# A change to a kernel

A Trainium2 kernel in Tile. Each change is traced through the code before it is run; then its result is given, and at the end why.

## The inputs

From the reference program:

~~~python
D_MODEL = 1024
BATCH = 1
SEQ = 256
DEPTH = 2
N_BRANCH = 4
MIX_W = D_MODEL // N_BRANCH
HEAD_DIM = 64
CONV_A_K = 31
NA_HEADS = MIX_W // HEAD_DIM
NA_ROWS = 8
NA_COLS = 16
GRID_W = 64
DIL_HEADS = MIX_W // HEAD_DIM
DIL_PAIRS = ((128, 1), (512, 4), (2048, 16))
SWA_Q_HEADS = MIX_W // HEAD_DIM
SWA_KV_HEADS = SWA_Q_HEADS // 2
SWA_WINDOW = 128
Q_BLOCK = 128
ROPE_THETA = 500000.0
ROPE_DIMS = HEAD_DIM // 4
D_FF = 2816
FFN_CONV_K = 3
EPS = 1e-6
NEG_INF = -1e30
IN_SIZES = (
    N_BRANCH * D_MODEL,
    2 * MIX_W,
    3 * NA_HEADS * HEAD_DIM,
    3 * DIL_HEADS * HEAD_DIM,
    SWA_Q_HEADS * HEAD_DIM,
    2 * SWA_KV_HEADS * HEAD_DIM,
)
N_IN = sum(IN_SIZES)
IN_SPLITS = [int(s) for s in np.cumsum(IN_SIZES)[:-1]]
CTX_LEN = 256
N_MOD = 9
D_MIX = 1024
F_GROUPS = 4
F_GROUP_DIM = 64
F_W = F_GROUPS * F_GROUP_DIM
CONV_HEADS = 4
CONV_HEAD_DIM = 64
CONV_W = CONV_HEADS * CONV_HEAD_DIM
CONV_K = 3
MLA_HEADS = 8
QK_NOPE = 64
QK_ROPE = 32
V_DIM = 64
OFF_F = 0
def setup_inputs(seed=0):
    out = dict(first_inputs(seed))
    for name, value in second_inputs(seed + 1).items():
        if name != "x":
            out[name + "_2"] = value
    return out
def setup_inputs(seed=0):
    import zlib
    import numpy as np
    out = dict(_drawn_inputs(seed))
    spreads = {}
    factors = {'g_mix': 3.826,
     'gate_b': 8.0,
     'a_conv_b': 5.487,
     'a_ln_g': 4.441,
     'a_ln_b': 8.0,
     'na_qn': 8.0,
     'na_kn': 8.0,
     'na_rpb': 3.624,
     'dil_qn': 8.0,
     'dil_kn': 8.0,
     'swa_qn': 8.0,
     'swa_kn': 8.0,
     'swa_sink': 8.0,
     'g_ffn': 2.687,
     'ffn_conv_b': 5.36,
     'ctx_2': 5.291,
     'ffn1_norm_2': 8.0,
     'mix_norm_2': 7.998,
     'q_norm_2': 64.0,
     'w_uq_2': 2.941,
     'kv_norm_2': 64.0,
     'ffn2_norm_2': 64.0,
     'final_norm_2': 8.162}
    for name, (base, spread) in spreads.items():
        noise = np.random.default_rng([zlib.crc32(name.encode()), seed]).standard_normal(out[name].shape)
        drawn = base * np.exp(spread * noise) if base else spread * noise
        out[name] = __import__('jax').numpy.asarray(drawn.astype(out[name].dtype))
    for name, factor in factors.items():
        out[name] = (out[name] * factor).astype(out[name].dtype)
    return out
~~~

## The kernel

This version passes the check below. Parts that the changes do not touch are left out, as marked.

~~~python
import math
from contextlib import ExitStack
import numpy as np
import concourse.bass as bass
import concourse.tile as tile
from concourse import mybir
from concourse.masks import make_identity
F32 = mybir.dt.float32
F32R = mybir.dt.float32r
BF16 = mybir.dt.bfloat16
AF = mybir.ActivationFunctionType
ALU = mybir.AluOpType
AX = mybir.AxisListType
P = 128
D = 1024
KD = 8
T = 256
DFF = 2816
KF = DFF // P
HF = KF // 2
LAYERS = 2
NU = 2
CHUNKS = ((0, 8), (8, 15), (15, 22))
EPS = 1e-6
NEG = -1e30
ATT_SCALE = 96.0 ** -0.5
_C1 = {}
_C2 = {}
def _columns(table, widths):
    o = 0
    for name, n in widths:
        table[name] = (o, n)
        o += n
    return o
# ... lines 35 to 37 left out
NF = 176
# ... lines 39 to 41 left out
def _cols(v):
    return v.reshape(-1, P).T
def _wtiles(w, cols):
    k, n = w.shape
    return w.reshape(k // P, P, n // cols, cols).transpose(2, 1, 0, 3)
def _qk_gain(g, rope):
    a = np.array(g, np.float32)
    if rope:
        a[:16] = 1.0
    return np.concatenate([a, a])
# ... lines 52 to 67 left out
    def ups(wu):
        pairs = wu.reshape(LAYERS, D, 2, KF, P).transpose(0, 1, 3, 2, 4).reshape(LAYERS, D, 2 * DFF)
        return np.stack([_wtiles(pairs[l], P) for l in range(LAYERS)])
    def downs(wd):
        return wd.reshape(LAYERS, 2, HF, P, KD, P).transpose(0, 1, 4, 3, 2, 5)
    o["w1u"] = ups(f["w_up"])
    o["w1d"] = downs(f["w_down"])
    def downs2(wd):
        return wd.reshape(LAYERS, KF, P, KD, P).transpose(0, 3, 2, 1, 4)
# ... lines 77 to 97 left out
    def put(t, table, name, l, v):
        s, n = table[name]
        t[l, :, s:s + n] = v
# ... lines 101 to 170 left out
class Net:
    def __init__(self, tc, ctx, aps, out):
        self.tc, self.nc, self.ctx, self.a, self.out = tc, tc.nc, ctx, aps, out
        pool = lambda name, bufs=1, **kw: ctx.enter_context(tc.tile_pool(name=name, bufs=bufs, **kw))
        self.const = pool("const")
        self.big = pool("big")
        self.psum = pool("psum", 8, space=bass.MemoryType.PSUM)
        self.mods = []
        self.hold = -1
        self.p_second = None
        self.nid = 0
        self.phase = ""
        self.gt = {}
    def nm(self, s):
        self.nid += 1
        return f"{self.phase}{s}{self.nid}"
    def t(self, tag, shape, bufs, dt=F32, pool=None):
        return (pool or self.big).tile(shape, dt, tag=tag, bufs=bufs, name=self.nm(tag))
    def ps(self, tag="ps", bufs=4):
        return self.psum.tile([P, 512], F32, tag=tag, bufs=bufs, name=self.nm(tag))
    def psc(self):
        return self.ps("sc", 2)
    def ptp(self):
        return self.ps("tp", 2)
    def f1(self):
        return self.t("f1", [P, 256], 4)
    def nq(self):
        return self.t("nq", [P, 256], 2)
    def f2(self):
        if self.p_second:
            return self.t("f2", [P, 512], 3, pool=self.p_second)
        return self.t("f2", [P, 512], 4, pool=self.p_first)
    def r4(self, *shape, more=False):
        if more:
            x = self.t("r4b", [P, 1028], 8, F32R, pool=self.p_second)
        else:
            x = self.t("r4", [P, 1028], 15, F32R)
        n = 1
        for v in shape:
            n *= v
        x = x[:, :n]
        if shape:
            names = "abcd"[:len(shape)]
            x = x.rearrange(f"p ({' '.join(names)}) -> p {' '.join(names)}",
                            **{n: s for n, s in zip(names[1:], shape[1:])})
        return x
    def raw(self, src):
        a, b = src.shape[1:]
        x = self.t("raw", [P, 1024], 4)[:, :a * b].rearrange("p (a b) -> p a b", a=a)
        self.nc.sync.dma_start(x, src)
        return x
    def weights(self, src, raw=None):
        a, b = src.shape[1:]
        x = self.raw(src) if raw is None else raw
        hi = self.t("whi", [P, 1024], 4, F32R)[:, :a * b].rearrange("p (a b) -> p a b", a=a)
        lo = self.t("wlo", [P, 1024], 4, F32R)[:, :a * b].rearrange("p (a b) -> p a b", a=a)
        if self.hold == 0:
            with self.tc.issue_after(self.root[0].ins), self.tc.issue_after(self.root[1].ins):
                self.split = self.parts(hi, lo, x)[1]
        else:
            self.split = self.parts(hi, lo, x)[1]
        self.hold -= 1
        return hi, lo
    def weights_half(self, src):
        x = self.raw(src)
        w = self.t("wm", [P, D], 2, F32R).rearrange("p (h a b) -> p h a b", h=2, a=4)
        self.parts(w[:, 0], w[:, 1], x)
        return w[:, 0], w[:, 1]
    def parts(self, hi, lo, src):
        act = self.nc.scalar.copy(hi, src)
        return act, self.nc.vector.tensor_tensor(lo, src, hi, ALU.subtract)
    def mm3(self, ps, L, R, st, sp, skip=False):
        mm = self.nc.tensor.matmul
        mm(ps, L[0], R[0], start=st, stop=False, skip_group_check=skip)
        mm(ps, L[0], R[1], start=False, stop=False, skip_group_check=skip)
        mm(ps, L[1], R[0], start=False, stop=sp, skip_group_check=skip)
# ... lines 247 to 259 left out
    def norm_fin(self, st, w=256, f=1.0):
        nc = self.nc
        ps = self.ptp()[:, :w]
        nc.tensor.matmul(ps, self.ones, st["S"], start=True, stop=False)
        nc.tensor.matmul(ps, self.ones, st["q"], start=False, stop=True)
        return self.rsqrt(ps, w, f)
# ... lines 266 to 279 left out
    def setup(self):
        nc, c = self.nc, self.const
        self.ident = c.tile([P, P], F32, name="ident")
        make_identity(nc, self.ident)
        self.ones = c.tile([P, P], F32, name="ones")
        nc.vector.memset(self.ones, 1.0 / D)
        self.eps_sq = c.tile([P, 1], F32, name="eps_sq")
        nc.vector.memset(self.eps_sq, 1.0 / EPS ** 2)
        self.eps = c.tile([P, 1], F32, name="eps")
        nc.scalar.activation(self.eps, self.eps_sq, AF.Abs_reciprocal_sqrt)
        self.xs = c.tile([P, KD, T], F32, name="xs")
        gx = c.tile([P, 32], F32, name="gx")
# ... lines 292 to 322 left out
        self.M = [[[c.tile([P, 24], F32, name=f"M{l}{s}{i}") for i in range(3)] for s in range(2)] for l in range(LAYERS)]
        self.A, self.B, self.G = {}, {}, {}
    def setup_later(self):
# ... lines 326 to 329 left out
        self.pf = c.tile([P, LAYERS, NF], F32, name="pf")
        nc.sync.dma_start(self.pf, p1[:, :, 0:NF])
        self.p2 = c.tile([P, LAYERS, N2], F32, name="p2")
        nc.sync.dma_start(self.p2, self.a["p2"].rearrange("l p n -> p l n"))
        self.cond = c.tile([P, 2, D], F32, name="cond")
# ... lines 335 to 352 left out
    def ctx_root(self):
        st = {}
        for i in range(2):
            x = self.raw(self.a["cT"][:, 4 * i:4 * i + 4, :])
            for j in range(4):
                self.norm_add(st, 4 * i + j, KD, x[:, j, :])
        self.Rc = self.t("Rc", [P, T], 1, pool=self.const)
        self.nc.vector.tensor_copy(self.Rc, self.norm_fin(st))
    def warm(self, after):
        x = self.t("warm", [P, 1], 2, pool=self.const)
        with self.tc.issue_after(after.ins):
            self.nc.scalar.activation(x, self.eps_sq, AF.Abs_reciprocal_sqrt)
        self.eps = x
    def c1(self, l, name, i, n=1):
        o = _C1[name][0] + i
        return self.pf[:, l, o:o + n] if o < NF else self.p1[:, l, o - NF:o - NF + n]
    def c2(self, l, name, i, n=1):
        o, _ = _C2[name]
        return self.p2[:, l, o + i:o + i + n]
    def queue_mods(self):
        for l in range(LAYERS):
            for step in range(3):
                for j in range(24):
                    for s in range(1 if l == 1 and 24 * step + j >= 40 else 2):
                        self.mods.append((l, step, j, s))
    def mod_step(self, n, upto=(LAYERS,)):
        nc = self.nc
        with self.tc.issue_after(self.split.ins):
            while n and self.mods and self.mods[0] < upto:
                n -= 1
                l, step, j, s = self.mods.pop(0)
                if s == 0:
                    self.wm = self.t("wm", [P, D], 2)
                    nc.sync.dma_start(self.wm, self.a["wm"][l, 24 * step + j])
                junk = self.t("junk", [P, D], 1, BF16)
                nc.vector.scalar_tensor_tensor(junk, self.wm, 1.0, self.cond[:, s, :], ALU.mult, ALU.mult,
                                               accum_out=self.M[l][s][step][:, j:j + 1])
    def mod_in(self, l, step):
# ... lines 391 to 393 left out
        for s in range(2):
# ... lines 395 to 397 left out
            M = self.M[l][s][step]
            nc.vector.tensor_tensor(self.BB[:, :, s], M[:, 0:8], self.c2(l, "b_mod", 24 * step, 8), ALU.add)
            A = self.t("MA", [P, 8], 4, pool=self.p_second)
# ... lines 401 to 403 left out
    def mod_out(self, l, step):
        nc = self.nc
        self.mod_step(999, (l, step, 24))
        for s in range(2):
            if s == 1 and l == 1 and step >= 1:
                continue
            G = self.t("MG", [P, 8], 4, pool=self.p_second)
            nc.vector.tensor_tensor(G, self.M[l][s][step][:, 16:24], self.c2(l, "b_mod", 24 * step + 16, 8), ALU.add)
            if step != 1:
                nc.vector.tensor_scalar(G, G, 0.5, None, ALU.mult)
            self.G[s] = G
    def mod_gate(self, l, step, d):
        self.mod_step(999, (l, step, 17 + d))
        if d == 0:
            for s in range(2):
                self.G[s] = self.t("MG", [P, 8], 4, pool=self.p_second)
        for s in range(2):
            self.nc.vector.tensor_scalar(self.G[s][:, d:d + 1], self.M[l][s][step][:, 16 + d:17 + d],
                                         self.c2(l, "b_mod", 24 * step + 16 + d), 0.5, ALU.add, ALU.mult)
    def h1(self, gain, R):
        nc = self.nc
        for k in range(KD):
            if k % 2 == 0:
                pair = self.r4(2, 2, T)
            f = self.f1()
            nc.vector.scalar_tensor_tensor(f, self.xs[:, k, :], gain[:, k:k + 1], R, ALU.mult, ALU.mult)
            self.parts(pair[:, k % 2, 0, :], pair[:, k % 2, 1, :], f)
            yield pair[:, k % 2, 0, :], pair[:, k % 2, 1, :]
    def add_x(self, st, d, ps, f=1.0):
        last = self.nc.vector.scalar_tensor_tensor(self.xs[:, d, :], ps, f, self.xs[:, d, :], ALU.mult, ALU.add)
        self.norm_add(st, d, KD, self.xs[:, d, :])
        if self.gain is not None:
            self.gained(d)
        return last
    def gained(self, d):
        if d == 0:
            self.pre = []
        if d % 2 == 0:
            self.pair = self.r4(2, 2, T)
        hi, lo = self.pair[:, d % 2, 0, :], self.pair[:, d % 2, 1, :]
        g = self.gain[:, d:d + 1]
        self.nc.scalar.activation(hi, self.xs[:, d, :], AF.Copy, scale=g)
        self.nc.vector.scalar_tensor_tensor(lo, self.xs[:, d, :], g, hi, ALU.mult, ALU.subtract)
        self.pre.append((hi, lo))
    def mix1(self, l, R):
        nc, a = self.nc, self.a
        big = self.p_first
# ... lines 451 to 454 left out
        def rope_tables():
            if l == 0:
                self.rope1 = self.t("rope1", [P, 2, 2, 16], 1, pool=big)
                nc.sync.dma_start(self.rope1, a["rope1"])
            g16 = self.f2()[:, :448].rearrange("p (a b c) -> p a b c", a=2, b=14)
            nc.sync.dma_start(g16, a["g16"][l])
            for tt in range(2):
                for cs in range(2):
                    nc.vector.tensor_tensor(rt[:, tt, cs], g16[:, cs],
                                            self.rope1[:, tt, cs, :].unsqueeze(1).to_broadcast([P, 14, 16]), ALU.mult)
        self.phase = "qkv"
        QK = [[self.t("gt", [P, 4 * T], 4, pool=big)[:, :n].rearrange("p (a b) -> p a b", b=64) for n in (1024, 384)]
              for _ in range(2)]
        V = [self.t("V1", [P, 640], 2, pool=big) for _ in range(2)]
# ... lines 469 to 493 left out
        def to_heads(i):
            self.phase = "tr"
            ps = self.ptp()[:, :T]
            for tt in range(2):
                x = QK[tt][i // 8][:, 2 * (i % 8):2 * (i % 8) + 2, :].rearrange("p a b -> p (a b)")
                nc.tensor.transpose(ps[:, tt * P:tt * P + P], x, self.ident)
            g = self.c1(l, "qkg", i)
            hi, lo = pairs[i // 2][:, i % 2, 0, :], pairs[i // 2][:, i % 2, 1, :]
            nc.scalar.activation(hi, ps, AF.Copy, scale=g)
            nc.vector.scalar_tensor_tensor(lo, ps, g, hi, ALU.mult, ALU.subtract)
            qkT[i] = (hi, lo)
# ... lines 505 to 507 left out
        for c in range(4):
# ... lines 509 to 513 left out
            for q in range(4):
                W = first[q] if q < len(first) else self.weights(a["w1q"][l, c, q])
# ... lines 516 to 555 left out
        Y = {}
# ... lines 557 to 567 left out
        def work(k):
            if 0 <= k < len(heads):
                next(heads[k])
        def more(n):
            for _ in range(n):
                if fill:
                    fill.pop(0)()
                if conv:
                    with self.tc.issue_after(self.split.ins):
                        next(conv, None)
        for slot in range(len(heads) + 2):
# ... lines 579 to 614 left out
    def load_next(self):
        self.first = [self.weights(x) for x in self.next]
    def norm_end(self, st, cols=False):
        self.hold = 0
        R = self.norm_fin(st)
        if cols:
            root = self.root
            self.cols = self.token_root(st)
            self.root = root
        return R
    def token_root(self, st):
        nc = self.nc
        ps = self.ptp()[:, :2]
        for tt in range(2):
            c = slice(tt * P, tt * P + P)
            nc.tensor.matmul(ps[:, tt:tt + 1], st["S"][:, c], self.ones[:, 0:1], start=True, stop=False)
            nc.tensor.matmul(ps[:, tt:tt + 1], st["q"][:, c], self.ones[:, 0:1], start=False, stop=True)
        return self.rsqrt(ps, 2)
    def times(self, src, h, n=T, bank=None):
        W = src if isinstance(src, tuple) else self.weights(src)
        ps = (bank or self.ps)()[:, :n]
        for k in range(KD):
            self.mm3(ps, (W[0][:, k, :], W[1][:, k, :]), h[k], k == 0, k == KD - 1)
        return ps
# ... lines 639 to 655 left out
    def conv(self, l, us, Y):
# ... lines 657 to 687 left out
        R = self.rsqrt(ps, T, 4.0)
# ... lines 689 to 704 left out
    def heads1(self):
        yt = self.r4(2, 2, T)
        return [(yt[:, j, 0, :], yt[:, j, 1, :]) for j in range(2)], yt
    def attend1(self, l, kind, p, qkT, V, yt):
        nc = self.nc
        big = self.p_first
# ... lines 711 to 752 left out
        PT = self.t("r4", [P, 1028], 15)[:, :1024].rearrange("p (a b c) -> p a b c", a=2, b=2)
# ... lines 754 to 764 left out
        py = self.ptp()[:, :T]
# ... lines 766 to 773 left out
    def values(self, py, V, PT):
        n = len(V)
        for kt in range(n):
            for e in range(2):
                d = slice(64 * e, 64 * e + 64)
                self.nc.tensor.matmul(py[d, :], V[kt][:, d], PT[e][kt], start=kt == 0, stop=kt == n - 1)
    def gates(self, l, n, h):
        nc = self.nc
        def unit(d):
            self.phase = f"g{n}"
            if d % 4 == 0:
                self.gt[n, d // 4] = self.t("gt", [P, 4 * T], 4, pool=self.p_first).rearrange("p (a b) -> p a b", a=4)
            ps = self.times(self.a["w1g"][l, 8 * n + d], h)
            nc.scalar.activation(self.gt[n, d // 4][:, d % 4, :], ps, AF.Tanh, scale=0.5,
                                 bias=self.g["hb", l][:, 8 * n + d:8 * n + d + 1])
        return [lambda d=d: unit(d) for d in range(KD)]
    def branch(self, l, n, Y, mixed):
        nc = self.nc
        W = {}
        def unit(c, j):
# ... lines 794 to 805 left out
            else:
                tmp = self.f2().rearrange("p (a b) -> p a b", a=2)
                nc.vector.scalar_tensor_tensor(tmp, gt, 1.0, ps, ALU.add, ALU.mult)
                nc.vector.tensor_tensor(m, m, tmp, ALU.add)
        return [lambda c=c, j=j: unit(c, j) for c in range(2) for j in range(2)]
    def ffn1(self, l, R):
        nc, a = self.nc, self.a
# ... lines 813 to 816 left out
        W = self.weights(a["w1u"][l, 2])
# ... lines 818 to 820 left out
        for j in range(KF):
            if j % 2 == 0:
                pair = self.r4(2, 2, T)
            us = []
            for i in range(2):
                if j:
                    ps = self.times(W if 2 * j + i == 2 else a["w1u"][l, 2 * j + i], h)
                else:
                    ps = self.f1()
                    nc.vector.tensor_tensor(ps, first[i], R, ALU.mult)
                if l == 1 and j % 3 == 2 and i == 0:
                    self.mod_step(1, (0, 0, 16))
                c = KF * i + j
                u = self.f1()
                nc.scalar.activation(u, ps, AF.Identity, bias=self.c1(l, "fb", c), scale=self.c1(l, "fw", 44 + c))
                nc.vector.scalar_tensor_tensor(u[:, 1:T], ps[:, 0:T - 1], self.c1(l, "fw", c), u[:, 1:T],
                                               ALU.mult, ALU.add)
                nc.vector.scalar_tensor_tensor(u[:, 0:T - 1], ps[:, 1:T], self.c1(l, "fw", 88 + c), u[:, 0:T - 1],
                                               ALU.mult, ALU.add)
                us.append(u)
            s = self.f1()
            act = nc.scalar.activation(s, us[0], AF.Silu)
            if l == 0 and j == 8:
                with self.tc.issue_after(act.ins):
                    nc.scalar.activation(self.cond, self.cond, AF.Silu)
            nc.vector.tensor_tensor(s, s, us[1], ALU.mult)
            self.parts(pair[:, j % 2, 0, :], pair[:, j % 2, 1, :], s)
            g.append((pair[:, j % 2, 0, :], pair[:, j % 2, 1, :]))
        st = {}
        self.phase = "dn"
        for d in range(KD):
            if l == 1 and d == 5:
                self.mod_in(0, 0)
                for k in range(5):
                    self.ahead(0, k, 0)
            ps = self.ps()[:, :T]
            for half in range(2):
                for k0, k1 in ((0, 6), (6, 11)):
                    W = self.weights(a["w1d"][l, half, d, :, k0:k1, :])
                    if k0 == 0 and (l == 0 or d < 4):
                        self.mod_step(1, (0, 0, 16))
                    if l == 1 and d in (5, 6):
                        k = 4 * (d - 5) + 2 * half + (k0 > 0)
                        with self.tc.issue_after(self.split.ins):
                            self.ahead(1, k, 0)
                    for k in range(k0, k1):
                        kk = half * HF + k
                        self.mm3(ps, (W[0][:, k - k0, :], W[1][:, k - k0, :]), g[kk], kk == 0, kk == KF - 1)
            if d == KD - 1:
                self.load_next()
            self.add_x(st, d, ps)
            if l == 1 and d >= 5:
                self.ahead(0, d, 0)
            if d == 5:
                self.warm(st["sq"])
        return self.norm_end(st, l == 0)
    def h2(self, s, R, x, k):
        nc = self.nc
        X = (self.xs, self.cs)[s]
        c = slice(s * T, s * T + T)
        f = self.f1()
        nc.vector.scalar_tensor_tensor(f, X[:, k, :], self.A[s][:, k:k + 1], R, ALU.mult, ALU.mult)
        b = self.B[s][:, k:k + 1]
        nc.scalar.activation(x[:, 0, c], f, AF.Identity, bias=b)
        nc.vector.scalar_tensor_tensor(x[:, 1, c], f, b, x[:, 0, c], ALU.add, ALU.subtract)
    def streams(self, Rs, ss, xs, third):
        for s in ss:
            for k in range(KD):
                if k == 5 and s == 0:
                    W = self.weights(third)
                self.h2(s, Rs[s], xs[k], k)
        return W
    def ahead(self, s, d, n4):
        nc = self.nc
        if d == 0 and s == 0:
            self.pre2 = {}
        if d not in self.pre2:
            x = self.r4(1028, more=d >= n4)
            self.pre2[d] = [[x[:, o:o + n] for o in (b, b + n)] for b, n in ((0, T + 2), (516, T))]
        if s == 0:
            b = [y[:, T:T + 2] for y in self.pre2[d][0]]
            self.parts(b[0], b[1], self.BB[:, d, :])
        x = [y[:, 0:T] for y in self.pre2[d][s]]
        X = (self.xs, self.cs)[s][:, d, :]
        a = self.A[s][:, d:d + 1]
        nc.scalar.activation(x[0], X, AF.Copy, scale=a)
        nc.vector.scalar_tensor_tensor(x[1], X, a, x[0], ALU.mult, ALU.subtract)
    def firsts(self, ns, more=()):
        Ws = self.first + list(more)
        pairs = []
        for j in range(len(Ws) // 2):
            pss = [self.psc() if j % 2 else self.ps() for _ in range(2)]
            pc = self.ps() if ns == 2 else None
            pss = [x[:, 0:T + 2] for x in pss] + [pc[:, i * T:i * T + T] for i in range(2) if ns == 2]
            pairs.append(pss)
            W = [w if isinstance(w, tuple) else None for w in Ws[2 * j:2 * j + 2]]
            for s, i in [(s, i) for s in range(ns) for i in range(2)] if j == 0 else [(s, i) for i in range(2) for s in range(ns)]:
                if W[i] is None:
                    W[i] = self.weights(Ws[2 * j + i])
                for k in range(KD):
                    self.mm3(pss[2 * s + i], (W[i][0][:, k, :], W[i][1][:, k, :]), self.pre2[k][s], k == 0, k == KD - 1)
        return pairs
    def rooted(self, outs, pss, Rs):
        nc = self.nc
        b = self.t("bs", [P, 4], 2, pool=self.p_second)
        for i in range(2):
            nc.vector.tensor_copy(b[:, 2 * i:2 * i + 2], pss[i][:, T:T + 2])
        for s, R in enumerate(Rs):
            for i in range(2):
                nc.vector.tensor_tensor(outs[i][:, s * T:s * T + T], pss[2 * s + i][:, 0:T], R, ALU.mult)
        return b
    def first_two(self, h):
        W = self.first
        pss = [self.ps()[:, :T] for _ in W]
        for k in range(KD):
            for w, ps in zip(W, pss):
                self.mm3(ps, (w[0][:, k, :], w[1][:, k, :]), h[k], k == 0, k == KD - 1)
        return pss
    def gated_add(self, s, d, ps):
        X = (self.xs, self.cs)[s]
        return self.nc.vector.scalar_tensor_tensor(X[:, d, :], ps, self.G[s][:, d:d + 1], X[:, d, :],
                                                   ALU.mult, ALU.add)
    def sums(self, Rs, more):
        nc = self.nc
        X = (self.xs, self.cs)
        self.B7 = {n: [] for n in ("x1", "x2", "c2", "t1", "t2", "t3", "t4")}
        tiles = (self.r4(1024, more=m) for m in more)
        def h(out, s, k):
            nc.vector.scalar_tensor_tensor(out, X[s][:, k, :], self.A[s][:, k:k + 1], Rs[s], ALU.mult, ALU.mult)
            nc.scalar.activation(out, out, AF.Identity, bias=self.B[s][:, k:k + 1])
        def two(f, a, b):
            x = next(tiles).rearrange("p (a b) -> p a b", a=2)
            self.parts(x[:, 0], x[:, 1], f)
            self.B7[a].append((x[:, 0, :T], x[:, 1, :T]))
            self.B7[b].append((x[:, 0, T:], x[:, 1, T:]))
        for k in range(4):
            c1, t3 = self.f1(), self.f1()
            f, f1 = self.f2(), self.f2()
            h(c1, 1, k)
            h(f[:, T:], 1, k + 4)
            nc.vector.tensor_tensor(t3, f[:, T:], c1, ALU.subtract)
            h(f1[:, :T], 0, k)
            nc.vector.tensor_tensor(f1[:, T:], f1[:, :T], c1, ALU.subtract)
            two(f1, "x1", "t1")
            nc.vector.scalar_tensor_tensor(f[:, :T], f1[:, T:], -1.0, f[:, T:], ALU.mult, ALU.subtract)
            two(f, "t2", "c2")
            f1 = self.f2()
            h(f1[:, :T], 0, k + 4)
            nc.vector.scalar_tensor_tensor(f1[:, T:], f[:, :T], -1.0, f1[:, :T], ALU.mult, ALU.subtract)
            two(f1, "x2", "t4")
            if k % 2 == 0:
                y = next(tiles).rearrange("p (a b) -> p a b", a=4)
            o = 2 * (k % 2)
            self.parts(y[:, o], y[:, o + 1], t3)
            self.B7["t3"].append((y[:, o], y[:, o + 1]))
    def seven(self, gate, up):
        nc = self.nc
        r1, r2 = self.raw(gate), self.raw(up)
        h = slice(0, 4), slice(4, 8)
        s = self.t("es", [P, 1024], 2, pool=self.p_second).rearrange("p (a b) -> p a b", a=8)
        W = {}
        def split(x, a, b=None):
            n = x.shape[1]
            hi, lo = [self.t(t, [P, 1024], 4, F32R)[:, :n * P].rearrange("p (a b) -> p a b", a=n)
                      for t in ("whi", "wlo")]
            self.split = self.parts(hi, lo, x)[1]
            W[a] = hi[:, h[0]], lo[:, h[0]]
            if b:
                W[b] = hi[:, h[1]], lo[:, h[1]]
        add = lambda o, a, b: nc.vector.tensor_tensor(o, a, b, ALU.add)
        split(r1, "11", "12")
        nc.sync.dma_start(s[:, h[1]], up[:, h[0]])
        nc.gpsimd.dma_start(s[:, h[1]], up[:, h[1]], accum_op=ALU.add)
        nc.gpsimd.dma_start(r2[:, h[0]], gate[:, h[0]], accum_op=ALU.add)
        add(s[:, h[0]], s[:, h[1]], r1[:, h[0]])
        split(s, "s2", "s1")
        split(r2, "s3", "22")
        add(r1[:, h[1]], s[:, h[0]], r1[:, h[1]])
        split(r1[:, h[1]], "s4")
        return W
    def product(self, ps, W, B, st, sp):
        for k in range(4):
            self.mm3(ps, (W[0][:, k, :], W[1][:, k, :]), self.B7[B][k], st and k == 0, sp and k == 3, True)
    def begin(self, gate, up):
        nc = self.nc
        u = {"W": self.seven(gate, up)}
        W = u["W"]
        u["r1"] = r1 = self.ps()[:, :T]
        self.product(r1, W["11"], "x1", True, False)
        m1 = self.f1()
        nc.scalar.copy(m1, r1)
        r2 = self.ps()[:, :T]
        self.product(r2, W["12"], "x2", True, True)
        u["y"] = self.f2()
        nc.vector.tensor_tensor(u["y"][:, :T], m1, r2, ALU.add)
        nc.scalar.activation(u["y"][:, :T], u["y"][:, :T], AF.Silu)
        return u
    def middle(self, u, between):
        nc = self.nc
        W, r1 = u["W"], u["r1"]
        self.product(r1, W["s2"], "t2", False, False)
        u["u2"] = self.f1()
        nc.scalar.copy(u["u2"], r1)
        between()
        u["r3"] = r3 = self.psc()[:, :T]
        self.product(r3, W["s1"], "t1", True, False)
        self.product(r1, W["s3"], "t3", False, False)
        u["u3"] = self.f1()
        nc.scalar.copy(u["u3"], r1)
        nc.vector.tensor_tensor(u["u3"], u["u3"], r3, ALU.add)
    def ends(self, u, out):
        nc = self.nc
        W, r1, r3, y = u["W"], u["r1"], u["r3"], u["y"]
        def first():
            self.product(r1, W["22"], "t4", False, True)
            nc.vector.scalar_tensor_tensor(y[:, :T], r1, -1.0, y[:, :T], ALU.mult, ALU.mult)
        def second():
            self.product(r3, W["s4"], "c2", False, True)
            c = y[:, T:]
            nc.vector.tensor_tensor(c, u["u2"], r3, ALU.add)
            nc.scalar.activation(c, c, AF.Silu)
            nc.vector.scalar_tensor_tensor(c, u["u3"], -1.0, c, ALU.mult, ALU.mult)
            self.parts(out[0], out[1], y)
        return [first, second]
    def ffn2s(self, l, step, Rs, tmore, gmore, n4):
        nc, a = self.nc, self.a
        wu, wd = ("w2u1", "w2d1") if step == 0 else ("w2u2", "w2d2")
        X = (self.xs, self.cs)
        self.phase = "f"
        first = self.firsts(2, [a[wu][l, i] for i in range(2, 2 * NU)])
        self.phase = "t"
        self.sums(Rs, tmore)
        out = [{}, {}]
        Rs_in, Rs = Rs, []
        for n, (j0, j1) in enumerate(CHUNKS):
            g, todo = [], []
            self.phase = "up"
            for jj, j in enumerate(range(j0, j1)):
                if j < NU:
                    s, s2 = self.f2(), self.f2()
                    bs = self.rooted((s, s2), first[j], Rs_in)
                    for i in range(2):
                        c = slice(i * T, i * T + T)
                        nc.scalar.activation(s[:, c], s[:, c], AF.Silu, bias=bs[:, i:i + 1])
                        nc.vector.scalar_tensor_tensor(s[:, c], s2[:, c], bs[:, 2 + i:3 + i], s[:, c],
                                                       ALU.add, ALU.mult)
                    x = self.r4(2, 512, more=gmore(jj))
                    self.parts(x[:, 0], x[:, 1], s)
                    g.append((x[:, 0], x[:, 1]))
                    continue
                u = self.begin(a[wu][l, 2 * j], a[wu][l, 2 * j + 1])
                if n or jj >= 6:
                    self.mod_step(1)
                if todo:
                    todo.pop(0)()
                self.middle(u, todo.pop(0) if todo else lambda: None)
                x = self.r4(2, 512, more=gmore(jj))
                g.append((x[:, 0], x[:, 1]))
                todo = self.ends(u, g[-1])
            for f in todo:
                f()
            if n == 2:
                self.mod_in(*((l, 1) if step == 0 else (1, 0)))
            self.phase = "dn"
            for d in range(KD):
                ps = self.ps()
                W = self.weights(a[wd][l, d, :, j0:j1, :])
                if n == 0:
                    self.mod_gate(l, step, d)
                elif n == 1:
                    self.mod_step(2)
                elif d < 5:
                    self.mod_step(1)
                if n == 2 and d == KD - 1:
                    self.load_next()
                for ss in ([[0], [1]] if n == 2 and d == KD - 1 else [[0, 1]]):
                    c = slice(ss[0] * T, (ss[-1] + 1) * T)
                    for k in range(j1 - j0):
                        self.mm3(ps[:, c], (W[0][:, k, :], W[1][:, k, :]), [x[:, c] for x in g[k]],
                                 k == 0, k == j1 - j0 - 1)
                    for s in ss:
                        self.gated_add(s, d, ps[:, s * T:s * T + T])
                        if n == 2:
                            self.norm_add(out[s], d, KD, X[s][:, d, :])
                            self.ahead(s, d, n4)
                            if d == KD - 1:
                                Rs.append(self.norm_end(out[s]))
                if n == 2 and d == 5:
                    self.warm(out[0]["sq"])
        return Rs
    def ffn2(self, l, step, R, nh, ng):
        nc, a = self.nc, self.a
        wu, wd = "w2u2", "w2d2"
        nu = 3
        self.phase = "e"
        first = self.firsts(1, [a[wu][l, i] for i in range(2, 2 * nu)])
        xs = [self.r4(2, 512, more=k >= nh) for k in range(KD)]
        W = self.streams([R], (0,), xs, a[wu][l, 2 * nu])
        h = [(x[:, 0, :T], x[:, 1, :T]) for x in xs]
        out = {}
        for half in range(2):
            g = []
            for jj in range(HF):
                j = half * HF + jj
                if j >= nu:
                    pss = []
                    for i in range(2):
                        pss.append(self.times(W if 2 * j + i == 2 * nu else a[wu][l, 2 * j + i], h))
                        self.mod_step(1)
                s = self.f2()[:, :T]
                if j >= nu:
                    nc.scalar.activation(s, pss[0], AF.Silu)
                    nc.vector.tensor_tensor(s, s, pss[1], ALU.mult)
                else:
                    s2 = self.f2()[:, :T]
                    bs = self.rooted((s, s2), first[j], [R])
                    nc.scalar.activation(s, s, AF.Silu, bias=bs[:, 0:1])
                    nc.vector.scalar_tensor_tensor(s, s2, bs[:, 2:3], s, ALU.add, ALU.mult)
                x = self.r4(2, 512, more=jj >= ng)
                self.parts(x[:, 0, :T], x[:, 1, :T], s)
                g.append((x[:, 0, :T], x[:, 1, :T]))
            if half == 0:
                self.mod_out(l, step)
            for d in range(KD):
                ps = self.ps()[:, :T]
                Ws = []
                for k0, k1 in ((0, 6), (6, 11)):
                    Ws.append((k0, k1, self.weights(a[wd][l, d, :, half * HF + k0:half * HF + k1, :])))
                for k0, k1, W in Ws:
                    for k in range(k0, k1):
                        self.mm3(ps, (W[0][:, k - k0, :], W[1][:, k - k0, :]), g[k], k == 0, k == HF - 1)
                if half == 1 and d:
                    self.turn(d - 1)
                self.gated_add(0, d, ps)
                if half == 1:
                    self.norm_add(out, d, KD, self.xs[:, d, :])
                if half == 1 and d == 5:
                    self.warm(out["sq"])
        self.finish(out)
    def turn(self, d):
        nc = self.nc
        if d == 0:
            self.turned = [[self.ps() if hf else self.psc() for hf in range(2)] for _ in range(2)]
        f = self.f1()
        nc.scalar.activation(f, self.xs[:, d, :], AF.Copy, scale=self.g["fin", 0][:, d:d + 1])
        for tt in range(2):
            ps = self.turned[tt][d // 4]
            nc.tensor.transpose(ps[:, (d % 4) * P:(d % 4) * P + P], f[:, tt * P:tt * P + P], self.ident)
    def finish(self, st):
        nc = self.nc
        R = self.token_root(st)
# ... lines 1172 to 1181 left out
    def lat_sq(self, pss, w):
        st = {}
        for i, ps in enumerate(pss):
            self.norm_add(st, i, len(pss), ps, w)
        return st
    def lat(self, st, pss, g, w):
        nc = self.nc
        n = len(pss)
        R = self.norm_fin(st, w, KD / n)
        out = []
        for i in range(n):
            f = self.f2()[:, :w]
            nc.vector.scalar_tensor_tensor(f, pss[i], g[:, i:i + 1], R, ALU.mult, ALU.mult)
            x = self.r4(2, 512)
            self.parts(x[:, 0, :w], x[:, 1, :w], f)
            out.append((x[:, 0, :w], x[:, 1, :w]))
        return out
    def mix2(self, l, Rs):
        nc, a = self.nc, self.a
        big = self.p_second
        qs = 2 if l == 0 else 1
        NQ = qs * T
# ... lines 1204 to 1209 left out
        W = self.streams(Rs, (0, 1), xs, a["w2i"][l, 2])
        h = [(x[:, 0, :], x[:, 1, :]) for x in xs]
        def proj(c, widths):
            pss = []
            for i, n in enumerate(widths):
                pss.append(self.times(a["w2i"][l, 2 * c + i], [[x[:, :n] for x in y] for y in h], n))
                self.mod_step(1 if c < 4 else 2, (l, 2, 16))
            return pss
# ... lines 1218 to 1233 left out
        K = [self.r4(2, 512, more=True) for _ in range(2)]
# ... lines 1235 to 1240 left out
        F = []
# ... lines 1242 to 1249 left out
        for j in range(2):
# ... lines 1251 to 1258 left out
            for s in range(qs):
# ... lines 1260 to 1262 left out
                nc.vector.scalar_tensor_tensor(y[:, o:o + T - 1], u[:, o + 1:o + T], w(2), y[:, o:o + T - 1],
                                               ALU.mult, ALU.add)
            us.append(y)
        cvs = []
        for j, ps in enumerate(proj(6, (NQ, NQ))):
            nc.vector.tensor_tensor(us[j], us[j], ps, ALU.mult)
            x = self.r4(2, 512)
            self.parts(x[:, 0, :NQ], x[:, 1, :NQ], us[j])
            cvs.append((x[:, 0, :NQ], x[:, 1, :NQ]))
        FO = self.fourier(F, qs, dd, dn)
        self.phase = "v"
        Wv = self.weights(a["w2kv"][l, 1])
        V = []
        for tt in range(4):
# ... lines 1277 to 1280 left out
            if tt % 2 == 0:
                x = f32("r4", 15)
            V.append(x[:, 512 * (tt % 2):512 * (tt % 2) + 512])
            nc.scalar.copy(V[tt], ps)
        self.phase = "hd"
        PTs = {}
        att = [self.r4(2, 512, more=p < 2) for p in range(4)]
        Q = {}
        W = {}
        def head(hd):
# ... lines 1291 to 1298 left out
            x = K[e]
            self.parts(x[0:64, 0, :], x[0:64, 1, :], W["p"][64 * e:64 * e + 64, :])
            ps = self.ps()[:, :NQ]
            for k in range(3):
                c = slice(e * P, e * P + P)
                self.mm3(ps, (W["q"][0][:, k, c], W["q"][1][:, k, c]), qn[k], k == 0, k == 2)
            f = self.f2()[:, :NQ]
            nc.vector.tensor_tensor(f, ps, rope[:, 0, :NQ], ALU.mult)
            q = self.r4(2, 512, more=True)
            self.parts(q[:, 0, :NQ], q[:, 1, :NQ], f)
            Q[hd] = q
        self.mod_out(l, 1)
        M = FO + cvs + [(x[:, 0, :NQ], x[:, 1, :NQ]) for x in att]
        X = (self.xs, self.cs)
        def fill(d):
            self.phase = "wa"
            if not 0 <= d < KD:
                return
            W = self.weights_half(a["w2o"][l, d, :, 0:4])
            self.mod_step(1, (l, 2, 16))
            ps = self.ps()[:, :NQ]
            for k in range(4):
                self.mm3(ps, (W[0][:, k, :], W[1][:, k, :]), M[k], k == 0, k == 3)
            for s in range(qs):
                self.gated_add(s, d, ps[:, s * T:s * T + T])
        gx = [self.attend2(0, h, Q, K, V, att, PTs) for h in range(8)]
        gc = [self.attend2(1, h, Q, K, V, att, PTs) for h in range(8)] if qs == 2 else []
        def step(g, k):
            if 0 <= k < len(g):
                next(g[k])
        for slot in range(8 + 3):
            self.phase = "hd"
# ... lines 1331 to 1341 left out
        st = [{} for _ in range(qs)]
        Rs = []
        for d in range(KD):
            W = self.weights(a["w2o"][l, d, :, 4:8])
# ... lines 1346 to 1353 left out
            else:
                self.load_next()
                ps = self.ps()
                for s in range(qs):
# ... lines 1358 to 1362 left out
                    self.ahead(s, d, 2)
                    Rs.append(self.norm_end(st[s]))
            if d == 5:
                self.warm(st[0]["sq"])
        return Rs
    def dft(self):
        dd = self.t("es", [P, 1024], 2, F32R, pool=self.p_second)[:, :512].rearrange("p (a b) -> p a b", a=2)
        f = self.f1()
        self.nc.sync.dma_start(f, self.a["dft"][:, 0:256])
        self.parts(dd[:, 0], dd[:, 1], f)
        dn = [self.t("wm", [P, D], 2, F32R).rearrange("p (a b) -> p a b", a=2) for _ in range(2)]
        self.parts(dn[0], dn[1], self.raw(self.a["dft"][:, 256:1280].rearrange("p (a b) -> p a b", a=2)))
        return dd, dn
    def fourier(self, F, qs, dd, dn):
        Z = {}
# ... lines 1378 to 1404 left out
    def attend2(self, s, hd, Q, Ks, V, att, PTs):
        nc = self.nc
        big = self.p_second
# ... lines 1408 to 1439 left out
        if s == 0:
            PT = self.t("wlo" if e else "whi", [P, 1024], 4).rearrange("p (a b) -> p a b", a=4)
# ... lines 1442 to 1449 left out
        else:
            if e == 0:
                PTs["c"] = self.t("r4", [P, 1028], 15)[:, :1024].rearrange("p (a b c) -> p a b c", a=2, b=2)
            PT = PTs["c"][:, e]
# ... lines 1454 to 1460 left out
        if e:
# ... lines 1462 to 1465 left out
            o = slice(s * T, s * T + T)
            self.parts(att[p][:, 0, o], att[p][:, 1, o], py)
        yield
    def run(self):
        self.body()
    def body(self):
# ... lines 1472 to 1474 left out
        with tc.tile_pool(name="first", bufs=1) as big:
            self.p_first = big
            st = {}
            for d in range(KD):
                self.norm_add(st, d, KD, self.xs[:, d, :])
            q0 = lambda l: [a["w1q"][l, 0, q] for q in range(2)]
            two = lambda w, l: [a[w][l, i] for i in range(2)]
            self.early = [self.weights(a["w1q"][0, 1, q]) for q in range(2)]
            R = self.norm_end(st, True)
            self.next = two("w1u", 0)
            R = self.mix1(0, R)
            self.next = q0(1)
            R = self.ffn1(0, R)
            self.next = two("w1u", 1)
            R = self.mix1(1, R)
        with tc.tile_pool(name="second", bufs=1) as big:
            self.p_second = big
            self.cs = big.tile([P, KD, T], F32, name="cs")
            nc.sync.dma_start(self.cs, a["cT"])
            self.next = two("w2u1", 0)
            R = self.ffn1(1, R)
            Rs = [R, self.Rc]
            for l in range(LAYERS):
                self.next = two("w2i", l)
                if l == 0:
                    Rs = self.ffn2s(l, 0, Rs, [False] * 14, lambda jj: jj > 0, 8)
                else:
                    Rs = self.ffn2s(l, 0, Rs, [i >= 7 for i in range(14)], lambda jj: jj == 0, 8)
                self.next = two("w2u2", l)
                Rs = self.mix2(l, Rs)
                if l == 0:
                    self.next = two("w2u1", 1)
                    Rs = self.ffn2s(l, 2, Rs, [False] * 14, lambda jj: True, 8)
                else:
                    self.next = None
                    self.ffn2(l, 2, Rs[0], 8, 7)
def build(arrays):
    import concourse.bacc as bacc
    nc = bacc.Bacc("TRN2", target_bir_lowering=False, num_devices=1)
    aps = {}
    for name, v in arrays.items():
        aps[name] = nc.dram_tensor(f"in_{name}", v.shape, mybir.dt.from_np(v.dtype), kind="ExternalInput").ap()
    out = nc.dram_tensor("out_y", (T, D), F32, kind="ExternalOutput").ap()
    with tile.TileContext(nc) as tc, ExitStack() as ctx:
        Net(tc, ctx, aps, out).run()
    return nc
def kernel(**inputs):
    from concourse.bass_utils import run_bass_kernel_spmd
    arrays = host_arrays(inputs)
    nc = build(arrays)
    r = run_bass_kernel_spmd(nc, [{f"in_{k}": v for k, v in arrays.items()}], core_ids=[0])
    y = r.results[0]["out_y"]
    return y[None]
~~~

## The check

Each version is built for the chip and then run in the instruction-level simulator with its race detector on. The run must end, and the outputs must be finite and agree with the reference within bounds. A version can fail by a data race, a semaphore race, a deadlock, NaN or inf, wrong values, a read of memory that it has not written, or a refusal by the build. The simulator fills memory that was never written with NaN and refuses most reads of bytes that still belong to an earlier tile. Tile gives a tile its slot at its first write; tiles of one tag take their slots in the order in which the code first writes them, while other ready work may be reordered; a deadlock over slots is found when the kernel is built.

## Change 1, to the kernel above

~~~diff
--- before.py
+++ after.py
@@ -19,7 +19,7 @@
 KF = DFF // P
 HF = KF // 2
 LAYERS = 2
-NU = 2
+NU = 3
 CHUNKS = ((0, 8), (8, 15), (15, 22))
 EPS = 1e-6
 NEG = -1e30
@@ -828,8 +828,8 @@
                 else:
                     ps = self.f1()
                     nc.vector.tensor_tensor(ps, first[i], R, ALU.mult)
-                if l == 1 and j % 3 == 2 and i == 0:
-                    self.mod_step(1, (0, 0, 16))
+                if i == 0 and (j % 2 if l == 1 else j > 9):
+                    self.mod_step(1, (0, 0, 24))
                 c = KF * i + j
                 u = self.f1()
                 nc.scalar.activation(u, ps, AF.Identity, bias=self.c1(l, "fb", c), scale=self.c1(l, "fw", 44 + c))
@@ -858,7 +858,7 @@
                 for k0, k1 in ((0, 6), (6, 11)):
                     W = self.weights(a["w1d"][l, half, d, :, k0:k1, :])
                     if k0 == 0 and (l == 0 or d < 4):
-                        self.mod_step(1, (0, 0, 16))
+                        self.mod_step(1, (0, 0, 24))
                     if l == 1 and d in (5, 6):
                         k = 4 * (d - 5) + 2 * half + (k0 > 0)
                         with self.tc.issue_after(self.split.ins):
@@ -945,34 +945,34 @@
         X = (self.xs, self.cs)
         self.B7 = {n: [] for n in ("x1", "x2", "c2", "t1", "t2", "t3", "t4")}
         tiles = (self.r4(1024, more=m) for m in more)
-        def h(out, s, k):
-            nc.vector.scalar_tensor_tensor(out, X[s][:, k, :], self.A[s][:, k:k + 1], Rs[s], ALU.mult, ALU.mult)
-            nc.scalar.activation(out, out, AF.Identity, bias=self.B[s][:, k:k + 1])
-        def two(f, a, b):
-            x = next(tiles).rearrange("p (a b) -> p a b", a=2)
+        def h(s, k):
+            f = self.f2().rearrange("p (a b) -> p a b", a=2)
+            for i in range(2):
+                nc.scalar.activation(f[:, i, :], X[s][:, k + 4 * i, :], AF.Copy, scale=self.A[s][:, k + 4 * i:k + 4 * i + 1])
+            nc.vector.tensor_tensor(f, f, Rs[s].unsqueeze(1).to_broadcast([P, 2, T]), ALU.mult)
+            for i in range(2):
+                nc.scalar.activation(f[:, i, :], f[:, i, :], AF.Identity, bias=self.B[s][:, k + 4 * i:k + 4 * i + 1])
+            return f
+        def two(f, *names):
+            x = next(tiles).rearrange("p (h a b) -> p h a b", h=2, a=2)
             self.parts(x[:, 0], x[:, 1], f)
-            self.B7[a].append((x[:, 0, :T], x[:, 1, :T]))
-            self.B7[b].append((x[:, 0, T:], x[:, 1, T:]))
+            for i, n in enumerate(names):
+                self.B7[n].append((x[:, 0, i, :], x[:, 1, i, :]))
         for k in range(4):
-            c1, t3 = self.f1(), self.f1()
-            f, f1 = self.f2(), self.f2()
-            h(c1, 1, k)
-            h(f[:, T:], 1, k + 4)
-            nc.vector.tensor_tensor(t3, f[:, T:], c1, ALU.subtract)
-            h(f1[:, :T], 0, k)
-            nc.vector.tensor_tensor(f1[:, T:], f1[:, :T], c1, ALU.subtract)
-            two(f1, "x1", "t1")
-            nc.vector.scalar_tensor_tensor(f[:, :T], f1[:, T:], -1.0, f[:, T:], ALU.mult, ALU.subtract)
-            two(f, "t2", "c2")
-            f1 = self.f2()
-            h(f1[:, :T], 0, k + 4)
-            nc.vector.scalar_tensor_tensor(f1[:, T:], f[:, :T], -1.0, f1[:, :T], ALU.mult, ALU.subtract)
-            two(f1, "x2", "t4")
+            x, c = h(0, k), h(1, k)
+            two(x, "x1", "x2")
+            t = self.f2().rearrange("p (a b) -> p a b", a=2)
+            nc.vector.tensor_tensor(t[:, 0], x[:, 0], c[:, 0], ALU.subtract)
+            nc.vector.tensor_tensor(t[:, 1], c[:, 1], c[:, 0], ALU.subtract)
+            two(t, "t1", "t3")
+            nc.vector.scalar_tensor_tensor(c[:, 0], t[:, 0], -1.0, c[:, 1], ALU.mult, ALU.subtract)
+            two(c, "t2", "c2")
             if k % 2 == 0:
-                y = next(tiles).rearrange("p (a b) -> p a b", a=4)
-            o = 2 * (k % 2)
-            self.parts(y[:, o], y[:, o + 1], t3)
-            self.B7["t3"].append((y[:, o], y[:, o + 1]))
+                y = next(tiles).rearrange("p (a h b) -> p a h b", a=2, h=2)
+            t4 = self.f1()
+            nc.vector.scalar_tensor_tensor(t4, c[:, 0], -1.0, x[:, 1], ALU.mult, ALU.subtract)
+            self.parts(y[:, k % 2, 0], y[:, k % 2, 1], t4)
+            self.B7["t4"].append((y[:, k % 2, 0], y[:, k % 2, 1]))
     def seven(self, gate, up):
         nc = self.nc
         r1, r2 = self.raw(gate), self.raw(up)
@@ -1048,6 +1048,8 @@
         X = (self.xs, self.cs)
         self.phase = "f"
         first = self.firsts(2, [a[wu][l, i] for i in range(2, 2 * NU)])
+        if self.mods and self.mods[0][3]:
+            self.mod_step(1)
         self.phase = "t"
         self.sums(Rs, tmore)
         out = [{}, {}]
@@ -1069,8 +1071,7 @@
                     g.append((x[:, 0], x[:, 1]))
                     continue
                 u = self.begin(a[wu][l, 2 * j], a[wu][l, 2 * j + 1])
-                if n or jj >= 6:
-                    self.mod_step(1)
+                self.mod_step(1 + (n > 0 and jj % 2))
                 if todo:
                     todo.pop(0)()
                 self.middle(u, todo.pop(0) if todo else lambda: None)
@@ -1089,7 +1090,7 @@
                     self.mod_gate(l, step, d)
                 elif n == 1:
                     self.mod_step(2)
-                elif d < 5:
+                elif d < 6:
                     self.mod_step(1)
                 if n == 2 and d == KD - 1:
                     self.load_next()
@@ -1315,7 +1316,6 @@
             if not 0 <= d < KD:
                 return
             W = self.weights_half(a["w2o"][l, d, :, 0:4])
-            self.mod_step(1, (l, 2, 16))
             ps = self.ps()[:, :NQ]
             for k in range(4):
                 self.mm3(ps, (W[0][:, k, :], W[1][:, k, :]), M[k], k == 0, k == 3)
@@ -1504,7 +1504,7 @@
                 Rs = self.mix2(l, Rs)
                 if l == 0:
                     self.next = two("w2u1", 1)
-                    Rs = self.ffn2s(l, 2, Rs, [False] * 14, lambda jj: True, 8)
+                    Rs = self.ffn2s(l, 2, Rs, [i == 13 for i in range(14)], lambda jj: True, 8)
                 else:
                     self.next = None
                     self.ffn2(l, 2, Rs[0], 8, 7)
~~~

### Trace

1. Hunks, in order.
- `NU = 3`: `firsts(2, ...)` gets 4 extra weights, giving three pairs; the rooted path covers j = 0, 1, 2. Tags `ps`, `sc`, `whi`, `wlo`, `raw`, `r4`, `r4b`.
- `ffn1` `mod_step` calls: condition and bound become `(0, 0, 24)`. Tags `wm`, `junk`, tiles `M`.
- `sums`: rewritten; `f2`, `f1`, and the `tiles` generator over `r4`/`r4b`.
- `ffn2s`: a `mod_step(1)` after `firsts`, a different count in the up loop, `d < 6` in the down loop.
- `fill` in `mix2`: one `mod_step` removed.
- `body`: `tmore` of `ffn2s(0, 2)` becomes `[i == 13 for i in range(14)]`, while `gmore` stays `lambda jj: True`.

2. PSUM banks with NU = 3. `pss = [self.psc() if j % 2 else self.ps() ...]`, `pc = self.ps()`. Pair 0 takes ps 1, 2, 3; pair 1 takes sc 1, 2 and ps 4; pair 2 wants ps 5, 6, 7. The `ps` tag has 4 slots, so pair 2 must wait for the three banks of pair 0, and those are last read by `rooted(... first[0] ...)`, which is written after `sums`. Does this wait close a cycle? `rooted` needs `f2` tiles, and these come after those of `sums`. So `sums` must finish without anything pair 2 holds. Pair 2 still reads all eight `pre2` tiles, so `pre2` and the tiles of `sums` must fit together, plus the g tile of jj = 0 if the `f2` rotation needs it. This is counted per call.

3. Call `ffn2s(0, 0)`. `pre2` comes from `ahead(0, k, 0)`, `more=d >= 0`, so 8 in `r4b`. `[False] * 14` puts 14 in `r4`. g for jj = 0 is `jj > 0` False: r4 total 15 of 15. `f2` has 3 slots: jj = 0 takes two, jj = 1 needs one released by the `parts` of jj = 0, whose g tile fits. `rooted(0)` runs, pair 2 gets its banks, `pre2` is released, and jj = 1 gets `r4b`. Over chunk 0, g is 1 in r4 (15) and 7 in r4b. No cycle.

4. Weights in `firsts`: six pairs of `whi`/`wlo` over 4 slots. Number 5 replaces number 1 and number 6 replaces number 2, both last read in pair 0. The added `mod_step(1)` is placed behind `self.split`, the split of number 6, which needs only those slots. No dependence on pair 2's banks; this closes.

5. The new `sums`. `next(tiles)` runs at k = 0: 0, 1, 2, y = 3; k = 1: 4, 5, 6; k = 2: 7, 8, 9, y = 10; k = 3: 11, 12, 13. That is 14, matching the lists. x, c and t are three live `f2` tiles with 3 slots in `p_second`; the next k's x waits for `t4`, which takes an `f1` and is free to run. Values: t1 = x1 - c1, t3 = c2' - c1 (c's second half minus its first), t2 = c1 - x1 - c2' by `-t1 - c[:,1]`, c2 = c[:,1], t4 = -t2 - x2. The old code had the same formulas, with t3 = h(k+4) - c1. The view `(a h b)` of y indexes `y[:, k % 2, 0]`, shape [P, 256], as `t4`. In `h`, scale then R then bias equals the old product up to rounding. Names and shapes agree.

6. `mod_step` bounds. Entries `(0, 0, j, s)` sort below `(0, 0, 24)` for all j < 24, and later `mod_in` and `mod_gate` still force their own prefixes. In `ffn1(0)`, `j > 9` comes after the `cond` Silu issued at j = 8, so the read of `self.cond` follows in code order. `1 + (n > 0 and jj % 2)` evaluates to 1 or 2. `self.wm` may be shared between s = 0 and s = 1; the added `if self.mods[0][3]` finishes an s = 1 remainder after `firsts`. Values stay produced before use.

7. Call `ffn2s(0, 2)`. `pre2` comes from `mix2` with `self.ahead(s, d, 2)`: 2 tiles in `r4`, 6 in `r4b`. New `tmore`: 13 in r4 (2 + 13 = 15) and tile 13 in `r4b` (6 + 1 = 7). g of jj = 0 makes 8 in r4b. So the start works: `rooted(0)` proceeds and pair 2 finishes, releasing `pre2`. This explains the change of `tmore`: with 14 in r4 the sum would be 16.

8. Does the rest of chunk 0 fit in `r4b`? After `pre2` is gone, tile 13 remains. It is `two(c, "t2", "c2")` at k = 3, so `B7["t2"][3]` and `B7["c2"][3]`. `middle` reads `self.product(r1, W["s2"], "t2", ...)` and `ends` reads `"c2"` for every j from 3 to 21, so the tile lives until the last up unit of chunk 2. Meanwhile `CHUNKS[0] = (0, 8)` gives jj = 0..7 and each does `self.r4(2, 512, more=gmore(jj))` with `gmore` always True:
- jj = 0: tile 13 + 1 = 2 slots.
- jj = 3: tile 13 + 4 = 5.
- jj = 6: tile 13 + 7 = 8, full.
- jj = 7: a ninth tile is wanted; `self.t("r4b", [P, 1028], 8, ...)` has 8.

9. Can any of the eight be released first? g tiles of chunk 0 are read by `self.mm3(ps[:, c], ..., [x[:, c] for x in g[k]], ...)` for d = 0..7, k = 0..7. At d = 0 the bank's chain includes k = 7, which reads the unwritten g[7]. The release of g[0] needs the d = 7 matmuls; those need the 4 `ps` slots to turn over, and each turnover needs a full chain through `gated_add`, thus g[7]. Releasing tile 13 needs the products of chunks 1 and 2, whose `ps` tiles are first written after the eight down tiles of chunk 0 in tag order, and those wait as above. g[7]'s first write, `self.parts(out[0], out[1], y)`, waits for a slot. Cycle: g[7] waits on g[0..6] or tile 13, which wait on g[7].

10. Was it in balance elsewhere? In the passing kernel this call had 14 in r4 and 8 g in r4b, 8 of 8. In `ffn2s(1, 0)`: `pre2` 8 in r4, `i >= 7` gives 7 in r4 (15) and 7 in r4b, g jj = 0 in r4b (8), and seven g in r4 (14). That fits. In `ffn2s(0, 2)` r4 has two free slots after `pre2`, but no g goes there because of `lambda jj: True`. The mismatch is confined to this call.

11. Left-out lines of `mix2` and `attend2` do not alter the count: the `r4b` tag, its depth, tile 13's readers and the eight g tiles are all printed. No new on-chip space is added, and the new vector and scalar operands are SBUF fp32 with legal broadcast inputs.

12. Weighing: the PSUM wait of pair 2 resolves in each call, and `sums` computes the same operands. The shortage in step 8 holds on every schedule, since nine tiles must be live together in eight slots. The forecast is that scheduling at build time stops on `r4b` in chunk 0 of the second block's `ffn2s(0, 2)`, as a deadlock over slots.

Verdict before the run: it deadlocks (chance of passing: 4 in 100).

### Result

The version deadlocked.

~~~text
DeadlockException: Deadlock detected!
Tile upes3215_18755 (needed by I-18760, InstDMACopy from kernel.py::992) is waiting for a slot of tag 'es' of pool 'second' (bufs=2); all of that tag's slots are held by upes3172_18515, upes3193_18619.
Tile dnwhi3144_18350 (needed by I-18352, InstTensorCopy from kernel.py::240) is waiting for a slot of tag 'whi' of pool 'big' (bufs=4); all of that tag's slots are held by dnwhi3122_18200, dnwhi3128_18237, dnwhi3132_18272, dnwhi3137_18309.
Tile upr4b3119_18166 (needed by I-18195, InstTensorCopy from kernel.py::240) is waiting for a slot of tag 'r4b' of pool 'second' (bufs=8); all of that tag's slots are held by tr4b3003_17476, upr4b3008_17496, upr4b3012_17512, upr4b3016_17528, upr4b3037_17634, upr4b3057_17766, upr4b3078_17900, upr4b3098_18032.
Tile upraw3170_18511 (needed by I-18512, InstDMACopy from kernel.py::220) is waiting for a slot of tag 'raw' of pool 'big' (bufs=4); all of that tag's slots are held by dnraw3143_18348, dnraw3150_18389, dnraw3157_18430, dnraw3164_18471.
Tile dnwm3160_18436 (needed by I-18437, InstDMACopy from kernel.py::386) is waiting for a slot of tag 'wm' of pool 'big' (bufs=2); all of that tag's slots are held by dnwm3146_18354, dnwm3153_18395.
If the tiles on a line above must be live at the same time, raise bufs= for their tag or give some of them another tag.
  line 1524, in kernel: nc = build(arrays)
  line 1518, in build: with tile.TileContext(nc) as tc, ExitStack() as ctx:
~~~

## Trying a fix

Steps 8 and 9 found it. The message's `r4b` line has one `tr4b` tile, tile 13 of `sums`, and seven `upr4b` tiles holding all eight slots, while `upr4b3119_18166`, g of jj = 7, waits. The `es`, `whi`, `raw` and `wm` lines are later work stalled behind it.

~~~diff
--- before.py
+++ after.py
@@ -1505,5 +1505,5 @@
                 if l == 0:
                     self.next = two("w2u1", 1)
-                    Rs = self.ffn2s(l, 2, Rs, [i == 13 for i in range(14)], lambda jj: True, 8)
+                    Rs = self.ffn2s(l, 2, Rs, [i == 13 for i in range(14)], lambda jj: jj < 7, 8)
                 else:
                     self.next = None
~~~

In chunk 0, `r4b` holds tile 13 and seven g tiles, 8 of 8; g of jj = 7 joins 13 tiles in `r4`, 14 of 15 once `pre2` is gone. Chunks 1 and 2 have seven units each, so they keep 8 in `r4b`. The next `ahead` takes `r4` slots that `sums` has freed. No space is added. The risk is a later fault, such as the order of `wm` tiles in the second `mix2`, or values, which the stopped build hid. Chance of passing: 84 in 100.

The patched version passed the check.

The run confirms that the build, the race checks and the values pass; the patched version was not run on a chip. The patch cures the fault: g of jj = 7 gets a real slot in `r4`, and everything else in change 1 stays. It gives up one spare `r4` slot during chunk 0. No other printed `ffn2s` call shows the same overcount. The other hunks passed together, so none is proven alone.

## Why change 1 failed

The rule that decides the case is slots per tag: tiles that must be live together cannot outnumber the `bufs` of their tag, whatever order is chosen. It comes from the code's own depths and from the build's search for a deadlock over slots. Before the change, `[False] * 14` kept every tile of `sums` out of `r4b`, so the eight g tiles of chunk 0 filled it exactly.

On a chip. The build stops while the instructions are being ordered, so no program exists and nothing reaches a chip.

The trace in hindsight. The forecast was right. Steps 8 and 9 decided it, and the recount agrees with both. At the start of the call the other tag is full too, 2 + 13 = 15 in `r4`, so the balance of step 7 holds; its split of `pre2` into 2 and 6 rests partly on left-out lines, since `self.ahead(s, d, 2)` is printed in `mix2` only for the last d. Steps 3 and 5 each err about an `f2` slot, which does not change their outcome. In step 3, `s2` of jj = 0 is last read by `scalar_tensor_tensor`, so jj = 1 can take its slot without the `parts` of jj = 0. In step 5, `t4` does not read `t`, so the next k's x can take the slot of `t` without waiting for `t4`. Step 6 leans partly on `mod_in`, whose lines are partly left out. The pass of the patched version, which keeps the rest of change 1, settles the doubts about three pairs in `firsts`, the rewritten `sums` and the moved `mod_step` calls as far as the simulator goes.

To carry over. When a change moves one long-lived tile to another tag, count that tag at the fullest point of every later loop during its life, not only at the start that the move was meant to relieve.
